# A change to a kernel

A Trainium2 kernel in raw Bass. Each change is traced through the code before it is run; then its result is given, and at the end why.

## The inputs

From the reference program:

~~~python
D_MODEL = 1024
BATCH = 1
SEQ = 512
DEPTH = 1
SSM_WIDTH = 512
SSM_GROUP = 16
SSM_GROUPS = SSM_WIDTH // SSM_GROUP
SSM_STATE = 64
DT_MIN = 1e-3
DT_MAX = 1e-1
N_HEADS = 8
HEAD_DIM = 64
ATTN_WIDTH = N_HEADS * HEAD_DIM
IDX_HEADS = 8
IDX_DIM = 64
TOPK_MAX = 256
Q_BLOCK = 128
N_EXPERTS = 64
TOP_K = 8
N_GROUPS = 8
TOPK_GROUPS = 4
EXPERT_DIM = 256
SHARED_DIM = 256
ROUTED_SCALE = 2.5
DISPATCH_BLOCK = 128
EPS = 1e-6
IN_SPLIT_SIZES = (SSM_WIDTH, ATTN_WIDTH, HEAD_DIM, HEAD_DIM, IDX_HEADS * IDX_DIM, IDX_DIM, IDX_HEADS, D_MODEL, D_MODEL)
IN_WIDTH = SSM_WIDTH + ATTN_WIDTH + 2 * HEAD_DIM + IDX_HEADS * IDX_DIM + IDX_DIM + IDX_HEADS + 2 * D_MODEL
kernel_name = "hybrid_s5_dsa_moe_adaln_block"
~~~

The reference program's inputs, by name, type and shape:

~~~text
x: float32 [1, 512, 1024]
c: float32 [1, 1024]
w_ada: float32 [1, 1024, 6144]
b_ada: float32 [1, 6144]
norm1_g: float32 [1, 1024]
w_in: float32 [1, 1024, 3784]
ssm_lambda_re: float32 [1, 32, 64]
ssm_lambda_im: float32 [1, 32, 64]
ssm_log_dt: float32 [1, 32]
ssm_b_re: float32 [1, 32, 64, 16]
ssm_b_im: float32 [1, 32, 64, 16]
ssm_c_re: float32 [1, 32, 16, 64]
ssm_c_im: float32 [1, 32, 16, 64]
ssm_d: float32 [1, 512]
ssm_w_glu: float32 [1, 512, 512]
ssm_b_glu: float32 [1, 512]
w_proj_ssm: float32 [1, 512, 1024]
w_proj_attn: float32 [1, 512, 1024]
w_out: float32 [1, 1024, 1024]
norm2_g: float32 [1, 1024]
w_router: float32 [1, 1024, 64]
router_bias: float32 [1, 64]
w_exp_gate: float32 [1, 64, 1024, 256]
w_exp_up: float32 [1, 64, 1024, 256]
w_exp_down: float32 [1, 64, 256, 1024]
w_sh_gate: float32 [1, 1024, 256]
w_sh_up: float32 [1, 1024, 256]
w_sh_down: float32 [1, 256, 1024]
norm_f_g: float32 [1024]
~~~

## The kernel

This version passes the check below. Parts that the changes do not touch are left out, as marked.

~~~python
import math
from contextlib import ExitStack
import concourse.bass as bass
from concourse import mybir
F32 = mybir.dt.float32
I32 = mybir.dt.int32
ALU = mybir.AluOpType
ACT = mybir.ActivationFunctionType
AX = mybir.AxisListType
P = 128
SEQ, DM = 512, 1024
TT, KD = SEQ // P, DM // P
G, GH, NS = 32, 16, 64
SW = G * GH
CH = 8
NC = SEQ // CH
NQ, QG = 4, G // 4
NH, HD = 8, 64
# ... lines 19 to 24 left out
MAGIC = 12582912.0
TWO_PI = 2 * math.pi
C1 = 6.28125
C2 = 1.9350051879882812e-03
C3 = TWO_PI - C1 - C2
SIN_MAX = 3.1415925
NB = 6
RING = 4
NEP = NE + RING
# ... lines 34 to 62 stand in the diff
    o += [("gs", d) for d in range(4, 8)] + [("ga", d) for d in range(4, 8)]
# ... lines 64 to 72 left out
for _g in ORDER:
    _v = _g[0] in BY_VECTOR or _g in (("sh", 2), ("sh", 3))
# ... lines 75 to 83 stand in the diff
LAST_USE = {("ssm", 0): ("ssm", 3), ("misc", 0): ("vw", 0), ("qi", 0): ("qiT", 3), ("q", 0): ("qT", 3),
# ... lines 85 to 87 left out
def a3(ap, n):
    return ap.rearrange("p (a b) -> p a b", a=n)
def build(nc, a, out):
    U2D = nc.dram_tensor("u2_rows", (SEQ, DM), F32, kind="Internal").ap()
    ACC = [nc.dram_tensor(f"expert_sum{n}", (SEQ + P, DM), F32, kind="Internal").ap() for n in range(2)]
    OVD = nc.dram_tensor("more_blocks", (MAXOV + 1, 3), I32, kind="Internal").ap()
    UD = nc.dram_tensor("u_ssm_rows", (SEQ, SW), F32, kind="Internal").ap()
    ctx = ExitStack()
    with ctx:
        def sb(name, shape, dt=F32):
            return ctx.enter_context(nc.sbuf_tensor(name, shape, dt))
        ring = sb("ring", [P, RING * 6144])
# ... lines 100 to 102 left out
        ADA = sb("ADA", [P, 6 * DM])
        uTs = sb("uTs", [P, KD * SEQ])
        uT = a3(uTs[:, :], KD)
        XT = sb("XT", [P, TT * DM])
        qT, qiT = a3(XT[:, 0:2048], 4), a3(XT[:, 2048:4096], 4)
        unat = a3(XT[:, 2048:4096], 4)
        yT, y2T = qiT, qT
        UB = sb("UB", [P, 4096])
        ut4 = a3(UB[:, :], TT)
        mixT = a3(UB[:, :], KD)
        kT = sb("kT", [P, SEQ])
        kiT = sb("kiT", [P, SEQ])
        vw = sb("vw", [P, TT, 72])
        GB = sb("GB", [P, DM])
# ... lines 117 to 119 left out
        iota = sb("iota", [P, SEQ])
# ... lines 121 to 123 left out
        sg, nsg = sm[:, 24:25], sm[:, 25:26]
        bglu = sm[:, 28:32]
# ... lines 126 to 132 left out
        dsk = sm[0:GH, 208:240]
        junk1, junkp = sm[:, 240:241], sm[:, 242:243]
# ... lines 135 to 143 stand in the diff
        def take(n):
# ... lines 145 to 152 stand in the diff
        Are, AimS = take(9 * G), take(9 * G)
        lam, dtb, th, m8 = take(64), take(32), take(32), take(32)
        E9, A9, N9 = score[:, 0:288], score[:, 288:576], score[:, 576:864]
        fcol = [score[:, 864 + 32 * n:896 + 32 * n] for n in range(5)]
        cn = a3(XT[:, 0:1024], 8)
        B1, B2 = XT[:, 1024:1536], XT[:, 1536:2048]
# ... lines 159 to 163 left out
        sab = a3(work[:, 6400:8448], 4)
        tmpv = work[:, 8448:8960]
        tmp2 = ADA[:, 0:512]
        sgb = a3(ADA[:, 0:2048], 4)
# ... lines 168 to 174 stand in the diff
                x_zero slot_hot list_done list_out x_tr x_out_s x_out_v gu_done g_silu h_ok hT_done hT_out expert_done
                y_out_s y_out_v ov_list ov_out ov_row ov_go ov_hot ov_ldone ov_idx ov_x ov_xt ov_xs ov_xv ov_gu
                ov_silu ov_h ov_ht ov_hts ov_y ov_yo ov_add all_added sums_joined fin_add fin_sq final out_done""".split():
            S[n] = ctx.enter_context(nc.semaphore(n))
# ... lines 179 to 184 stand in the diff
        def bank(g):
            return ps[ORDER[g] % NB]
        def done(eng, g):
            eng.wait_ge(S["group_done"], ORDER[g] + 1)
            return bank(g)
        def taken(eng, g):
            v, n = TAKEN_OUT[g]
            eng.wait_ge(S["out_vector" if v else "out_scalar"], n)
        def takes(ins, g):
            return ins.then_inc(S["out_vector" if TAKEN_OUT[g][0] else "out_scalar"], 1)
# ... lines 195 to 198 left out
        def arrived(eng, g):
            n = ITEMS[g]
            eng.wait_ge(s_in[n % 3], in_value[g])
            return strm[n % 3]
# ... lines 203 to 207 left out
        def bc(ap, n, axis):
            shape = list(ap.shape)
            return ap.unsqueeze(axis).broadcast_to(shape[:axis] + [n] + shape[axis:])
# ... lines 211 to 223 left out
        idx = sb("idx", [P, RING], I32)
# ... lines 225 to 240 left out
        gsm = scr[:, 2852:2856]
# ... lines 242 to 250 stand in the diff
            with eng.Fori(1, NE // RING - 1) as blk:
# ... lines 252 to 255 left out
        def is_first(blk, r):
            return isinstance(blk, int) and RING * blk + r == 0
# ... lines 258 to 263 stand in the diff
                n = ITEMS[g]
# ... lines 265 to 288 left out
                else:
# ... lines 290 to 304 stand in the diff
                def src(w):
# ... lines 306 to 337 left out
            for t in range(TT):
                sp.dma_start(XT[:, DM * t:DM * (t + 1)], ACC[0][P * t:P * (t + 1), :]).then_inc(sum_in[t], 16)
                sp.dma_start(ut4[:, t], ACC[1][P * t:P * (t + 1), :]).then_inc(sum_in[t], 16)
# ... lines 341 to 345 left out
        def _(pool):
            n_o = [0]
            E = nc.gpsimd
            def link(ins):
# ... lines 350 to 378 stand in the diff
            E.iota(pp1, [[1, 1]], base=1, channel_multiplier=1, allow_small_or_imprecise_dtypes=True)
            link(E.memset(ident[:], 0.0))
            E.affine_select(out=lower[:], in_=ones[:], compare_op=ALU.is_gt, fill=0.0, base=0,
                            pattern=[[1, P]], channel_multiplier=-1)
# ... lines 383 to 418 stand in the diff
            nr, den, fr, fi, t1 = fcol
# ... lines 420 to 443 left out
            E.tensor_tensor(Zb, Zb, T512, ALU.subtract).then_inc(S["b_ok"], 1)
            pool.wait_ge(S["b_ok"], 1)
# ... lines 446 to 452 left out
            def causal(i):
                pool.wait_ge(S["relu_free"], NH * i)
                d = sc_of[i][:, P * i:P * (i + 1)]
# ... lines 456 to 471 stand in the diff
                pool.wait_ge(S["ba_ok"], q + 1)
                taken(pool, ("cT", 3))
                tt(v4(CA), coef(X, 9, q), powers(Are, 0, 9, q))
                for lo, n in ((0, 4), (4, 4), (8, 1)):
# ... lines 476 to 478 left out
                    if lo < 8:
# ... lines 480 to 485 stand in the diff
                    last = E.tensor_tensor(v4(W2)[:, :, lo:lo + 4], v4(W2)[:, :, lo:lo + 4], v4(T512), ALU.add)
# ... lines 487 to 497 stand in the diff
            causal(1)
# ... lines 499 to 530 left out
            E.memset(XT[:, 0:2048], 0.0).then_inc(S["x_zero"], 1)
            pool.wait_ge(S["x_zero"], 1)
            def gather(par, col, s):
                pool.sem_inc(S["pool_turn"], 1)
                E.indirect_dma_start(xg[par], None, U2D, bass.IndirectOffsetOnAxis(idx[:, col:col + 1], 0),
                                     bounds_check=SEQ - 1, oob_is_err=False).then_inc(s, 16)
            def add(par, s):
# ... lines 538 to 543 stand in the diff
                pool.wait_ge(S["y_out_v"], e + 1)
# ... lines 545 to 582 left out
            for t in range(TT):
                pool.wait_ge(sum_in[t], 32)
                E.tensor_tensor(ut4[:, t], ut4[:, t], XT[:, DM * t:DM * (t + 1)], ALU.add).then_inc(S["sums_joined"], 1)
        @block.scalar
        def _(act):
            A = nc.scalar.activation
            n_o = [0]
            def link(ins):
# ... lines 591 to 597 stand in the diff
            A(dtb, dtb, ACT.Exp).then_inc(S["dt_exp"], 1)
# ... lines 599 to 602 left out
            A(junk1, ssq[:, 3:4], ACT.Copy).then_inc(S["squares"], 1)
            def root(c, count):
                act.wait_ge(S["inverse"], count)
                A(rstd[:, c], rstd[:, c], ACT.Sqrt).then_inc(S["root"], 1)
            act.wait_ge(S["angles"], 1)
            A(E9, E9, ACT.Exp)
            A(AimS, AimS, ACT.Sin)
            A(Are, Are, ACT.Sin).then_inc(S["sines"], 1)
            def out_copy(g, dst, width=512, func=ACT.Copy, view=None):
                b = done(act, g)
                src = b[:, 0:width] if view is None else view(b)
                takes(A(dst, src, func), g)
# ... lines 615 to 626 stand in the diff
                src = UB[0:NC, :].rearrange("c (s n) -> c s n", s=CH)[:, :, c0:c0 + GH * QG]
                A(uperm.rearrange("c (g s h) -> c s g h", g=QG, s=CH), src.rearrange("c s (g h) -> c s g h", g=QG),
                  ACT.Copy).then_inc(S["u_perm"], 1)
                out_copy(("uc", q), uc)
                Yv = UB[0:NC, :].rearrange("c (t g h) -> c g t h", t=CH, h=GH)
                for n in range(2):
                    g0 = QG * q + 4 * n
                    for g in range(4):
                        b = done(act, ("y", q, n))
                        ins = A(Yv[:, g0 + g], b[0:NC, P * g:P * (g + 1)].rearrange("c (t h) -> c t h", h=GH), ACT.Copy)
                    takes(ins, ("y", q, n))
            def indexer(i):
                w = P * (i + 1)
                for h in range(NH):
                    n = NH * (i - 1) + h
# ... lines 642 to 648 stand in the diff
                    out_copy(("uT", t, n), uT[:, 4 * n:4 * n + 4, P * t:P * (t + 1)], view=lambda b: a3(b[:, :], 4))
            for t in range(TT):
# ... lines 651 to 686 stand in the diff
                    n = NH * i + h
# ... lines 688 to 691 left out
                for h in range(NH):
                    if h + 1 < NH:
                        prob(h + 1)
                    n = NH * i + h
# ... lines 696 to 703 stand in the diff
                    act.wait_ge(S["y2_ok"], m - 1)
                takes(A(tb[m % 2], b[:], ACT.Sigmoid, bias=bglu[:, m:m + 1]), ("glu", m))
            act.wait_ge(S["mixed"], 4)
            for d in range(4, 8):
# ... lines 708 to 714 stand in the diff
                link(A(XT[:, 0:DM], H[:, t, :], ACT.Square, accum_out=ssq[:, t:t + 1]))
            A(junk1, ssq[:, 3:4], ACT.Copy).then_inc(S["squares"], 1)
# ... lines 717 to 725 left out
            act.dma_start(GB[:], a["norm_f_g"].rearrange("(a d) -> a d", a=1).broadcast_to((P, DM))).then_inc(S["norm_in"], 16)
            def copy_x(par, tr, count, s):
                act.wait_ge(tr, count)
                A(xgT[par][:, 0:4], a3(ps[1][:, :], 4), ACT.Copy).then_inc(s, 1)
# ... lines 730 to 760 left out
            for t in range(TT):
                act.wait_ge(S["fin_add"], t + 1)
                A(XT[:, DM * t:DM * (t + 1)], H[:, t, :], ACT.Square, accum_out=ssq[:, t:t + 1]).then_inc(S["fin_sq"], 1)
                root(slice(t, t + 1), 3 + t)
        @block.vector
        def _(dve):
            V = nc.vector
            n_o = [0]
            def link(ins):
                n_o[0] += 1
                ins.then_inc(S["vector_o"], 1)
                dve.wait_ge(S["vector_o"], n_o[0])
            def signal(ins, s, count):
                ins.then_inc(S[s], 1)
                dve.wait_ge(S[s], count)
# ... lines 776 to 787 stand in the diff
                part, j = n // 4, n % 4
                acc = ADA[:, 2048 * part:2048 * (part + 1)]
                for k in range(2):
                    ins = V.scalar_tensor_tensor(acc, slot[:, k], csil[:, 2 * j + k:2 * j + k + 1], acc, ALU.mult, ALU.add)
                    if k == 0:
                        link(ins)
                signal(ins, "ada_sum", n + 1)
            def ada_out(n):
                out(V.tensor_copy(ADA[:, 512 * n:512 * (n + 1)], done(dve, ("ada", n))[:]), ("ada", n))
            def rms_scale(c, count):
                link(V.tensor_scalar(var[:, c], ssq[:, c], 1.0 / DM, EPS, ALU.mult, ALU.add))
                V.reciprocal(rstd[:, c], var[:, c]).then_inc(S["inverse"], 1)
                dve.wait_ge(S["root"], count)
# ... lines 801 to 808 left out
            dve.wait_ge(S["norm_in"], 16)
# ... lines 810 to 832 stand in the diff
                takes(V.tensor_tensor(GV, b[:], SIN, ALU.mult), ("v2", q))
                taken(dve, ("v2", q))
                link(V.tensor_tensor(Vt, Vt, GV, ALU.add))
                link(V.tensor_tensor_scan(GV, D0, Vt, 0.0, ALU.mult, ALU.add))
# ... lines 837 to 842 stand in the diff
                    n = NH * (i - 1) + h
                    taken(dve, ("idx", i, h))
                    wcol = wis[:, i, h:h + 1]
                    if h == 0:
                        ins = V.tensor_scalar(sc_of[i], relu[:, n % 2, 0:w], wcol, None, ALU.mult)
                    else:
                        ins = V.scalar_tensor_tensor(sc_of[i], relu[:, n % 2, 0:w], wcol, sc_of[i], ALU.mult, ALU.add)
                    signal(ins, "relu_free", n + 1)
            def top_k(i, r0, r1):
                if r0 == 0:
                    dve.wait_ge(S["causal"], i)
# ... lines 854 to 882 stand in the diff
                link(V.tensor_tensor(Mb[i], Mb[i], sc_of[i], ALU.add))
            for i in range(TT):
# ... lines 885 to 895 left out
                dve.wait_ge(S["prob"], NH * (i + 1))
                link(V.reciprocal(rinv[:, hd], rsum[:, hd]))
                dve.wait_ge(S["av_done"], NH * (i + 1))
                if i:
                    done(dve, ("yaT", i - 1))
                V.tensor_tensor(a3(yat, NH), a3(ps[6 + i % 2][:, :], NH), bc(rinv[:, hd], HD, 2), ALU.mult).then_inc(S["y_att"], 1)
            for m in range(4):
                taken(dve, ("glu", m))
# ... lines 904 to 909 stand in the diff
                takes(V.tensor_tensor(mixT[:, d], b[:], sgb[:, d % 4], ALU.mult), ("ps", d))
# ... lines 911 to 921 left out
            dve.wait_ge(S["squares"], 2)
# ... lines 923 to 1070 left out
        def _(pe):
            mm = nc.tensor.matmul
            def tr(o, i):
                k = i.shape[0]
                return nc.tensor.transpose(o, i, ident[0:k, 0:k])
            def begin(g):
                n = ORDER[g]
                assert n == begun[0], (g, n, begun[0])
                begun[0] += 1
                if n >= NB:
                    taken(pe, AT[n - NB])
                return bank(g)
            def end(ins):
                ins.then_inc(S["group_done"], 1)
# ... lines 1085 to 1090 left out
            pe.wait_ge(S["consts"], 1)
            pe.wait_ge(S["lam_in"], 64)
# ... lines 1093 to 1103 stand in the diff
            def transposed_rows(name):
                for t in range(TT):
                    pe.wait_ge(S["u_tile" if name == "uT" else "u2_tile"], t + 1)
# ... lines 1107 to 1111 left out
            def projection_t(name, n, w, c0):
                ins = product((name, n), [(w[:, k, c0:c0 + P], uT[:, k]) for k in range(KD)])
                end(ins)
            def s5_build(q):
                pe.wait_ge(S["ba_ok"], q + 1)
                for n in range(2):
                    b = begin(("bT", q, n))
                    for g in range(4):
                        ins = tr(b[:, P * g:P * (g + 1)], BA[:, P * (4 * n + g):P * (4 * n + g + 1)])
                    end(ins)
                pe.wait_ge(S["ca_ok"], q + 1)
                for n in range(2):
# ... lines 1124 to 1129 stand in the diff
            def s5_apply(q):
                pe.wait_ge(S["u_perm"], q + 1)
# ... lines 1132 to 1147 left out
                end(ins)
# ... lines 1149 to 1154 stand in the diff
                        gg = 4 * n + g
# ... lines 1156 to 1160 left out
            def indexer(i):
                for h in range(NH):
                    o = 64 * (h % 2)
                    end(product(("idx", i, h), [(qiT[o:o + 64, h // 2, P * i:P * (i + 1)], kiT[o:o + 64, 0:P * (i + 1)])],
                                cols=P * (i + 1)))
# ... lines 1166 to 1168 left out
            taken(pe, ("uT", TT - 1, 1))
# ... lines 1170 to 1176 stand in the diff
            b = begin(("vw", 0))
            for t in range(TT):
# ... lines 1179 to 1208 stand in the diff
                b = begin(("yT", m))
# ... lines 1210 to 1216 stand in the diff
                def logits(h):
                    o = 64 * (h % 2)
                    end(product(("lg", i, h), [(qT[o:o + 64, h // 2, P * i:P * (i + 1)], kT[o:o + 64, 0:w_])], cols=w_))
                def values(h):
# ... lines 1221 to 1230 left out
                for h in range(NH):
# ... lines 1232 to 1235 left out
                    b = begin(("pT", i, h))
# ... lines 1237 to 1242 stand in the diff
                pe.wait_ge(S["y_att"], i + 1)
# ... lines 1244 to 1393 left out
~~~

## The check

Each version is built for the chip and then run in the instruction-level simulator with its race detector on. The run must end, and the outputs must be finite and agree with the reference within bounds. A version can fail by a data race, a semaphore race, a deadlock, NaN or inf, wrong values, a read of memory that it has not written, or a refusal by the build. The simulator fills memory that was never written with NaN and refuses most reads of bytes that still belong to an earlier tile.

## Change 1, to the kernel above

~~~diff
--- before.py
+++ after.py
@@ -34,29 +34,30 @@
 MAXOV = SEQ * EK // (P + 1)
 XB = SEQ // P - 1
 O_SSM, O_Q, O_K, O_V, O_QI, O_KI, O_WI, O_GS, O_GA = 0, 512, 1024, 1088, 1152, 1664, 1728, 1736, 2760
+FILL = [(2, 1), (2, 5), (3, 1), (3, 5)]
 def groups_in_order():
     def s5_build(q):
         return [("bT", q, n) for n in range(2)] + [("K", q, n) for n in range(2)]
     def s5_apply(q):
         return [("uc", q), ("v1", q), ("v2", q)] + [("y", q, n) for n in range(2)]
-    o = [("lam", 0)] + [("cT", j) for j in range(4)]
-    o += [("ada", n) for n in range(4)]
+    o = [("lam", 0)] + [("ada", n) for n in range(4)]
     o += [("uT", t, n) for t in range(TT) for n in range(2)]
-    o += [("ssm", t) for t in range(TT)]
-    o += s5_build(0) + [("kiT", 0), ("kT", 0), ("vw", 0)] + s5_apply(0)
-    o += [("qiT", m) for m in range(4)] + [("idx", 1, h) for h in range(NH)]
-    o += s5_build(1) + [("idx", 2, h) for h in range(NH)] + s5_apply(1)
-    o += [("idx", 3, h) for h in range(NH)]
-    o += s5_build(2) + [("qT", m) for m in range(4)] + s5_apply(2) + s5_build(3)
-    o += [("ada", n) for n in range(4, 12)]
-    o += [("gs", d) for d in range(4)] + s5_apply(3)
-    o += [("yT", m) for m in range(4)] + [("ga", d) for d in range(4)]
+    o += [("ssm", t) for t in range(TT)] + [("cT", j) for j in range(4)]
+    o += [("kiT", 0), ("kT", 0), ("vw", 0)] + [("qiT", m) for m in range(4)]
+    o += [("idx", 1, h) for h in range(NH)] + s5_build(0)
+    o += [("idx", 2, h) for h in range(NH)] + s5_apply(0) + s5_build(1)
+    o += [("idx", 3, h) for h in range(NH)] + s5_apply(1) + s5_build(2)
+    o += [("gs", d) for d in range(4)] + s5_apply(2) + s5_build(3)
+    o += [("ada", n) for n in range(4, 12)] + s5_apply(3)
+    o += [("qT", m) for m in range(4)] + [("yT", m) for m in range(4)]
     for i in range(TT):
         o += [("lg", i, 0), ("lg", i, 1)]
         for h in range(NH):
             if h + 2 < NH:
                 o.append(("lg", i, h + 2))
             o.append(("pT", i, h))
+            if (i, h) in FILL:
+                o.append(("ga", FILL.index((i, h))))
         o.append(("yaT", i))
     o += [("glu", m) for m in range(4)]
     o += [(n, d) for d in range(4) for n in ("ps", "pa")]
@@ -75,9 +76,9 @@
     TAKEN_OUT[_g] = (_v, 1 + sum(1 for v, _ in TAKEN_OUT.values() if v == _v))
 AT = {n: g for g, n in ORDER.items()}
 def stream_items():
-    o = [("A", n) for n in range(4)] + [("ssm", 0)] + [("A", n) for n in range(4, 6)] + [("misc", 0)]
-    o += [("A", n) for n in range(6, 9)] + [("qi", 0)] + [("A", n) for n in range(9, 12)] + [("q", 0)]
-    o += [("gs", 0), ("ga", 0), ("glu", 0), ("pp", 0), ("gs", 1), ("ga", 1), ("pp", 1)]
+    o = [("A", n) for n in range(4)] + [("ssm", 0), ("misc", 0), ("A", 4), ("qi", 0), ("A", 5), ("A", 6), ("gs", 0)]
+    o += [("A", n) for n in range(7, 12)] + [("q", 0), ("ga", 0)]
+    o += [("glu", 0), ("pp", 0), ("gs", 1), ("ga", 1), ("pp", 1)]
     o += [("out", 0), ("out", 1), ("sh", 0), ("shd", 0)]
     return o
 ITEMS = {g: n for n, g in enumerate(stream_items())}
@@ -135,9 +136,9 @@
         kd = sm[0:GH, 300:428]
         score = sb("score", [P, 1152])
         sc_of = {1: score[:, 0:256], 2: score[:, 256:640], 3: score[:, 640:1152]}
-        relu = a3(ADA[:, 0:1024], 2)
+        relu = a3(GB[:, :], 2)
         K16s = sb("K16s", [P, 1024])
-        K16 = K16s[0:GH, :]
+        K16 = K16s[64:64 + GH, :]
         uperm = K16s[0:NC, :]
         lamn = K16s[0:G, 0:256]
         at = [0]
@@ -145,8 +146,9 @@
             at[0] += n
             assert at[0] <= 12288
             return work[:, at[0] - n:at[0]]
-        BA, W1, CA, W2, W3 = take(1024), take(1024), take(1152), take(1024), take(1024)
-        uc, Vt = BA[:, 0:512], BA[:, 512:1024]
+        BA, W1, W2, W3 = take(1024), take(1024), take(1024), take(1024)
+        CAb = [take(1152), XT[:, 512:1664]]
+        uc, Vt = take(512), XT[:, 0:512]
         COS, SIN = take(512), take(512)
         Xb, Zb, X, Z = take(512), take(512), take(512), take(512)
         T512, D0, GV, GC, GS = take(512), take(512), take(512), take(512), take(512)
@@ -168,7 +170,7 @@
         ps = [ctx.enter_context(nc.psum_tensor(f"ps{b}", [P, 512], F32)) for b in range(8)]
         S = {}
         for n in """x_in c_in b_in norm_in lam_in ct_in bt_in dt_in dsk_in bglu_in bias_in consts ada_zero
-                c_silu dt_exp angles sines squares u_tile ada_sum pool_turn u_perm inverse root empties ov_em xz_ok b_ok ba_ok ca_ok w2_ok tables k_full toeplitz
+                c_silu dt_exp angles sines squares u_tile ada_sum pool_turn u_perm inverse root empties ov_em b_ok ba_ok ca_ok w2_ok phase_args phases zeros acc_zero scan_zero gates_ok toeplitz
                 u_rows u_chunks rotated relu_free causal dist t_max prob av_done y_att y2_ok mixed h_out
                 u2_tile u2_rows masks slots shared hbase heads
                 group_done out_scalar out_vector vector_o scalar_o pool_o
@@ -179,6 +181,7 @@
         y_added = [ctx.enter_context(nc.semaphore(f"y_added{n}")) for n in range(2)]
         ov_w = [ctx.enter_context(nc.semaphore(f"ov_weights{n}")) for n in range(2)]
         gathered = [ctx.enter_context(nc.semaphore(f"gathered{n}")) for n in range(2)]
+        b_in = [ctx.enter_context(nc.semaphore(f"b_in{n}")) for n in range(2)]
         sum_in = [ctx.enter_context(nc.semaphore(f"sum_in{t}")) for t in range(TT)]
         s_in = [ctx.enter_context(nc.semaphore(f"stream_in{s}")) for s in range(3)]
         w_in_sem = [ctx.enter_context(nc.semaphore(f"expert_in{s}")) for s in range(RING)]
@@ -242,9 +245,9 @@
         ovrow = sb("ovrow", [1, 3 * (MAXOV + 1) + 1], I32)
         ovi = sb("ovi", [P, 3], I32)
         assert MAXOV + 1 <= 32
-        ADD0 = 16 * (TT + 1)
         def added(eng, blk, r):
-            eng.wait_ge(y_added[r % 2], blk * (8 * RING) + (16 * (r // 2 + 1) + ADD0))
+            if not isinstance(blk, int) or RING * blk + r >= 0:
+                eng.wait_ge(y_added[r % 2], blk * (8 * RING) + 16 * (r // 2 + 1))
         def over_blocks(step, eng):
             for r in range(RING):
                 step(0, r)
@@ -258,6 +261,18 @@
         def follows(blk, r, n):
             return not isinstance(blk, int) or RING * blk + r + n < NE
         block = ctx.enter_context(nc.Block())
+        def reduce_angle(E, link, ang, n, t):
+            link(E.tensor_scalar(n, ang, 1.0 / TWO_PI, MAGIC, ALU.mult, ALU.add))
+            link(E.tensor_scalar(n, n, MAGIC, None, ALU.subtract))
+            for c in (C1, C2, C3):
+                link(E.tensor_scalar(t, n, c, None, ALU.mult))
+                link(E.tensor_tensor(ang, ang, t, ALU.subtract))
+        def sin_cos_args(E, link, ang, n, sin_arg, cos_arg):
+            link(E.tensor_scalar(cos_arg, ang, math.pi / 2, None, ALU.add))
+            link(E.tensor_scalar(n, cos_arg, math.pi, TWO_PI, ALU.is_gt, ALU.mult))
+            link(E.tensor_tensor(cos_arg, cos_arg, n, ALU.subtract))
+            link(E.tensor_scalar(cos_arg, cos_arg, SIN_MAX, -SIN_MAX, ALU.min, ALU.max))
+            return E.tensor_scalar(sin_arg, ang, SIN_MAX, -SIN_MAX, ALU.min, ALU.max)
         @block.sync
         def _(sp):
             def load(g):
@@ -290,15 +305,22 @@
                     sp.dma_start(a3(slot[:, 0:2048], 2), rows(a["w_sh_down"][0])).then_inc(s, 16)
                     sp.dma_start(a3(slot[:, 2048:2560], 8), rows(a["w_router"][0])).then_inc(s, 16)
             sp.dma_start(c_in, a["c"][0].rearrange("(p k) -> p k", k=KD)).then_inc(S["c_in"], 16)
-            sp.wait_ge(S["ada_zero"], 1)
-            sp.dma_start(ADA[0:1, :], a["b_ada"][0:1, :]).then_inc(S["b_in"], 16)
             for g in ITEMS:
-                if g == ("A", 6):
+                if g == ("misc", 0):
+                    sp.wait_ge(S["zeros"], 1)
+                    for j in range(TT + 1):
+                        for n in range(2):
+                            sp.dma_start(ACC[n][P * j:P * (j + 1), :], W3).then_inc(S["acc_zero"], 16)
+                if g == ("A", 5):
                     sp.wait_ge(S["u_rows"], 16 * TT)
                     for s in range(CH):
                         sp.dma_start(UB[0:NC, 512 * (7 - s):512 * (8 - s)],
                                      UD.rearrange("(c s) n -> c s n", s=CH)[:, s, :]).then_inc(S["u_chunks"], 16)
                 load(g)
+                if g[0] == "A" and g[1] < 2:
+                    c = slice(0, 2 * DM) if g[1] == 0 else slice(2 * DM, 6 * DM)
+                    sp.wait_ge(S["ada_zero"], g[1] + 1)
+                    sp.dma_start(ADA[0:1, c], a["b_ada"][0:1, c]).then_inc(b_in[g[1]], 16)
                 if g == ("A", 1):
                     sp.dma_start(H[:], a["x"][0].rearrange("(t p) d -> p t d", p=P)).then_inc(S["x_in"], 16)
             def expert(r, blk):
@@ -350,29 +372,10 @@
                 n_o[0] += 1
                 ins.then_inc(S["pool_o"], 1)
                 pool.wait_ge(S["pool_o"], n_o[0])
-            E.memset(ADA[:], 0.0).then_inc(S["ada_zero"], 1)
-            for j, w in enumerate(("ssm_lambda_re", "ssm_lambda_im")):
-                for half in range(2):
-                    pool.dma_start(lamn[:, P * j + 64 * half:P * j + 64 * half + 64], a[w][0]).then_inc(S["lam_in"], 16)
-            pool.dma_start(dtb, a["ssm_log_dt"][0:1, :].broadcast_to((P, G))).then_inc(S["dt_in"], 16)
-            for j in range(4):
-                for n, pair in enumerate((("ssm_c_re", "ssm_c_im"), ("ssm_c_im", "ssm_c_re"))):
-                    for half, w in enumerate(pair):
-                        pool.dma_start(cn[:, 2 * j + n, 64 * half:64 * half + 64],
-                                       a[w][0, 8 * j:8 * j + 8].rearrange("g h p -> (g h) p")).then_inc(S["ct_in"], 16)
-            for dst, pair in ((B1, ("ssm_b_re", "ssm_b_im")), (B2, ("ssm_b_im", "ssm_b_re"))):
-                for half, w in enumerate(pair):
-                    pool.dma_start(a3(dst, G)[64 * half:64 * half + 64], a[w][0].rearrange("g p h -> p g h")).then_inc(S["bt_in"], 16)
-            with nc.allow_non_contiguous_dma(reason="1024 values in all"):
-                pool.dma_start(dsk, a["ssm_d"][0].rearrange("(g h) -> h g", h=GH)).then_inc(S["dsk_in"], 16)
-                pool.dma_start(bglu, a["ssm_b_glu"][0].rearrange("(m p) -> p m", p=P)).then_inc(S["bglu_in"], 16)
             link(E.memset(ones[:], 1.0))
             E.affine_select(out=sg, in_=ones[:, 0:1], compare_op=ALU.is_gt, fill=-1.0, base=64, pattern=[[0, 1]], channel_multiplier=-1)
             E.affine_select(out=nsg, in_=ones[:, 0:1], compare_op=ALU.is_ge, fill=-1.0, base=-64, pattern=[[0, 1]], channel_multiplier=1)
-            E.memset(W3, 0.0)
-            E.memset(GC, 0.0)
-            E.memset(GS, 0.0)
-            E.memset(UB[:, 0:DM], 0.0)
+            E.memset(W3, 0.0).then_inc(S["zeros"], 1)
             E.iota(iota[:], [[1, SEQ]], base=0, channel_multiplier=0, allow_small_or_imprecise_dtypes=True)
             E.iota(tokid, [[P, TT]], base=0, channel_multiplier=1, allow_small_or_imprecise_dtypes=True)
             E.iota(dummy, [[1, 1]], base=SEQ, channel_multiplier=1, allow_small_or_imprecise_dtypes=True)
@@ -383,36 +386,23 @@
             E.affine_select(out=ident[:], in_=ident[:], compare_op=ALU.not_equal, fill=1.0, base=0,
                             pattern=[[-1, P]], channel_multiplier=1).then_inc(S["consts"], 1)
             pool.wait_ge(S["consts"], 1)
-            for j in range(TT + 1):
-                for n in range(2):
-                    pool.dma_start(ACC[n][P * j:P * (j + 1), :], UB[:, 0:DM]).then_inc(y_added[n], 16)
+            E.memset(GC, 0.0)
+            E.memset(GS, 0.0).then_inc(S["scan_zero"], 1)
             lr, li = lam[:, 0:32], lam[:, 32:64]
             taken(pool, ("lam", 0))
             pool.wait_ge(S["dt_exp"], 1)
-            def reduce_angle(ang, n, t):
-                link(E.tensor_scalar(n, ang, 1.0 / TWO_PI, MAGIC, ALU.mult, ALU.add))
-                link(E.tensor_scalar(n, n, MAGIC, None, ALU.subtract))
-                for c in (C1, C2, C3):
-                    link(E.tensor_scalar(t, n, c, None, ALU.mult))
-                    link(E.tensor_tensor(ang, ang, t, ALU.subtract))
-            def sin_cos(ang, n, sin_arg, cos_arg, k):
-                link(E.tensor_scalar(cos_arg, ang, math.pi / 2, None, ALU.add))
-                link(E.tensor_scalar(n, cos_arg, math.pi, TWO_PI, ALU.is_gt, ALU.mult))
-                link(E.tensor_tensor(cos_arg, cos_arg, n, ALU.subtract))
-                link(E.tensor_scalar(cos_arg, cos_arg, SIN_MAX, -SIN_MAX, ALU.min, ALU.max))
-                E.tensor_scalar(sin_arg, ang, SIN_MAX, -SIN_MAX, ALU.min, ALU.max).then_inc(S["angles"], 1)
-                pool.wait_ge(S["sines"], k)
             def tt(o, x, y, op=ALU.mult):
                 link(E.tensor_tensor(o, x, y, op))
             tt(m8, lr, dtb)
             tt(th, li, dtb)
-            reduce_angle(th, N9[:, 0:32], T512[:, 0:32])
+            reduce_angle(E, link, th, N9[:, 0:32], T512[:, 0:32])
             tau = bc(iota[:, 0:9], G, 2)
             tt(a3(E9, 9), tau, bc(m8, 9, 1))
             tt(a3(A9, 9), tau, bc(th, 9, 1))
-            reduce_angle(A9, N9, T512[:, 0:288])
+            reduce_angle(E, link, A9, N9, T512[:, 0:288])
             link(E.tensor_copy(th, A9[:, 256:288]))
-            sin_cos(A9, N9, AimS, Are, 1)
+            sin_cos_args(E, link, A9, N9, AimS, Are).then_inc(S["angles"], 1)
+            pool.wait_ge(S["sines"], 1)
             tt(Are, Are, E9)
             tt(AimS, AimS, E9)
             link(E.tensor_copy(m8, E9[:, 256:288]))
@@ -456,16 +446,13 @@
                 E.affine_select(out=d, in_=d, compare_op=ALU.is_ge, fill=MASKED, base=0,
                                 pattern=[[-1, P]], channel_multiplier=1).then_inc(S["causal"], 1)
             def s5_tables(q):
+                CA = CAb[q % 2]
                 if q:
-                    pool.wait_ge(S["rotated"], q)
-                tt(a3(D0, QG), bc(iota[:, 0:NC], QG, 1), bc(th[:, QG * q:QG * (q + 1)], NC, 2))
-                reduce_angle(D0, SIN, COS)
-                sin_cos(D0, T512, SIN, COS, 2 + q)
-                link(E.tensor_scalar(SIN, SIN, sg, None, ALU.mult))
-                link(E.tensor_copy(a3(D0, QG), bc(m8[:, QG * q:QG * (q + 1)], NC, 2)))
-                E.memset(a3(D0, QG)[:, :, 0:1], 0.0).then_inc(S["tables"], 1)
-                if q:
-                    taken(pool, ("y", q - 1, 1))
+                    taken(pool, ("bT", q - 1, 1))
+                if q > 1:
+                    taken(pool, ("y", q - 2, 1))
+                if q == 1:
+                    taken(pool, ("cT", 3))
                 tt(v4(BA), coef(Xb, 8, q), powers(Are, 0, 8, q))
                 tt(v4(CA[:, 0:1024]), coef(Zb, 8, q), powers(AimS, 0, 8, q))
                 E.tensor_tensor(BA, BA, CA[:, 0:1024], ALU.add).then_inc(S["ba_ok"], 1)
@@ -480,6 +467,8 @@
                         link(last)
                 last.then_inc(S["ca_ok"], 1)
                 pool.wait_ge(S["ca_ok"], q + 1)
+                if q:
+                    taken(pool, ("y", q - 1, 1))
                 tt(v4(W2), coef(Z, 8, q), powers(Are, 1, 8, q))
                 for lo in (0, 4):
                     tt(v4(T512), coef(X, 4, q), powers(AimS, lo + 1, 4, q))
@@ -487,11 +476,6 @@
                     if lo == 0:
                         link(last)
                 last.then_inc(S["w2_ok"], 1)
-                pool.wait_ge(S["k_full"], q + 1)
-                for j in range(CH):
-                    s = CH - 1 - j
-                    pool.dma_start(a3(W3, QG)[GH * j:GH * (j + 1), :, GH * s:P],
-                                   a3(K16, QG)[:, :, 0:GH * (CH - s)]).then_inc(S["toeplitz"], 16)
                 pool.wait_ge(S["w2_ok"], q + 1)
             s5_tables(0)
             s5_tables(1)
@@ -538,6 +522,7 @@
                 pool.sem_inc(S["pool_turn"], 1)
                 E.indirect_dma_start(ACC[par], bass.IndirectOffsetOnAxis(adx[:, par:par + 1], 0), ye[par], None,
                                      compute_op=ALU.add, bounds_check=SEQ + P - 1).then_inc(s, 16)
+            pool.wait_ge(S["acc_zero"], 32 * (TT + 1))
             def add_expert(blk, r):
                 e = blk * RING + r
                 pool.wait_ge(S["y_out_s"], e + 1)
@@ -591,7 +576,22 @@
                 n_o[0] += 1
                 ins.then_inc(S["scalar_o"], 1)
                 act.wait_ge(S["scalar_o"], n_o[0])
+            for j, w in enumerate(("ssm_lambda_re", "ssm_lambda_im")):
+                for half in range(2):
+                    act.dma_start(lamn[:, P * j + 64 * half:P * j + 64 * half + 64], a[w][0]).then_inc(S["lam_in"], 16)
+            act.dma_start(dtb, a["ssm_log_dt"][0:1, :].broadcast_to((P, G))).then_inc(S["dt_in"], 16)
             act.dma_start(GB[:], a["norm1_g"][0:1, :].broadcast_to((P, DM))).then_inc(S["norm_in"], 16)
+            for j in range(4):
+                for n, pair in enumerate((("ssm_c_re", "ssm_c_im"), ("ssm_c_im", "ssm_c_re"))):
+                    for half, w in enumerate(pair):
+                        act.dma_start(cn[:, 2 * j + n, 64 * half:64 * half + 64],
+                                       a[w][0, 8 * j:8 * j + 8].rearrange("g h p -> (g h) p")).then_inc(S["ct_in"], 16)
+            for dst, pair in ((B1, ("ssm_b_re", "ssm_b_im")), (B2, ("ssm_b_im", "ssm_b_re"))):
+                for half, w in enumerate(pair):
+                    act.dma_start(a3(dst, G)[64 * half:64 * half + 64], a[w][0].rearrange("g p h -> p g h")).then_inc(S["bt_in"], 16)
+            with nc.allow_non_contiguous_dma(reason="1024 values in all"):
+                act.dma_start(dsk, a["ssm_d"][0].rearrange("(g h) -> h g", h=GH)).then_inc(S["dsk_in"], 16)
+                act.dma_start(bglu, a["ssm_b_glu"][0].rearrange("(m p) -> p m", p=P)).then_inc(S["bglu_in"], 16)
             act.wait_ge(S["c_in"], 16)
             A(csil, c_in, ACT.Silu).then_inc(S["c_silu"], 1)
             act.wait_ge(S["dt_in"], 16)
@@ -615,12 +615,18 @@
             def s5_build(q):
                 for n in range(2):
                     out_copy(("bT", q, n), W1[:, 512 * n:512 * (n + 1)])
+                taken(act, ("K", q, 1))
+                if q == 0:
+                    act.wait_ge(S["acc_zero"], 32 * (TT + 1))
+                for j in range(CH):
+                    s = CH - 1 - j
+                    act.dma_start(a3(W3, QG)[GH * j:GH * (j + 1), :, GH * s:P],
+                                  a3(K16, QG)[:, :, 0:GH * (CH - s)]).then_inc(S["toeplitz"], 16)
             def phases(q):
-                act.wait_ge(S["angles"], 2 + q)
+                act.wait_ge(S["phase_args"], q + 1)
                 A(SIN, SIN, ACT.Sin)
-                A(COS, COS, ACT.Sin).then_inc(S["sines"], 1)
+                A(COS, COS, ACT.Sin).then_inc(S["phases"], 1)
             def s5_apply(q):
-                act.wait_ge(S["toeplitz"], 16 * CH * (q + 1))
                 if q == 0:
                     act.wait_ge(S["u_chunks"], 16 * CH)
                 c0 = GH * QG * q
@@ -642,7 +648,6 @@
                     if n >= 2:
                         act.wait_ge(S["relu_free"], n - 1)
                     out_copy(("idx", i, h), relu[:, n % 2, 0:w], w, ACT.Relu)
-            phases(0)
             root(slice(0, TT), 1)
             for t in range(TT):
                 for n in range(2):
@@ -651,36 +656,34 @@
                 out_copy(("ssm", t), unat[:, t, :])
                 taken(act, ("ssm", t))
                 act.dma_start(UD[P * t:P * (t + 1), :], unat[:, t, :]).then_inc(S["u_rows"], 16)
-            s5_build(0)
             out_copy(("kiT", 0), kiT[:])
             out_copy(("kT", 0), kT[:])
             out_copy(("vw", 0), vw[:], view=lambda b: a3(b[:, 0:288], 4))
-            s5_apply(0)
             act.wait_ge(S["u_rows"], 16 * TT)
             for m in range(4):
                 out_copy(("qiT", m), qiT[:, m, :])
+            act.wait_ge(S["u_tile"], TT)
+            phases(0)
             indexer(1)
+            s5_build(0)
+            indexer(2)
+            s5_apply(0)
             phases(1)
             s5_build(1)
-            indexer(2)
+            indexer(3)
             s5_apply(1)
-            indexer(3)
             phases(2)
             s5_build(2)
-            act.wait_ge(S["b_ok"], 1)
-            for m in range(4):
-                out_copy(("qT", m), qT[:, m, :])
+            for d in range(4):
+                out_copy(("gs", d), sgb[:, d, :], func=ACT.Sigmoid)
             s5_apply(2)
             phases(3)
             s5_build(3)
-            act.wait_ge(S["relu_free"], 3 * NH)
-            for d in range(4):
-                out_copy(("gs", d), sgb[:, d, :], func=ACT.Sigmoid)
             s5_apply(3)
             for m in range(4):
+                out_copy(("qT", m), qT[:, m, :])
+            for m in range(4):
                 out_copy(("yT", m), yT[:, m, :], func=ACT.Gelu_apprx_tanh)
-            for d in range(4):
-                out_copy(("ga", d), sab[:, d, :], func=ACT.Sigmoid)
             for i in range(TT):
                 w = P * (i + 1)
                 def prob(h):
@@ -696,8 +699,13 @@
                     if n >= 2:
                         act.wait_ge(S["av_done"], n - 1)
                     out_copy(("pT", i, h), pTb[n % 2][:, 0:w], w)
+                    if (i, h) in FILL:
+                        d = FILL.index((i, h))
+                        out_copy(("ga", d), sab[:, d, :])
                 out_copy(("yaT", i), yaT[:, :, P * i:P * (i + 1)], view=lambda b: a3(b[:, :], 4))
             act.wait_ge(S["bglu_in"], 16)
+            taken(act, ("ga", 3))
+            A(sab, sab, ACT.Sigmoid).then_inc(S["gates_ok"], 1)
             for m in range(4):
                 b = done(act, ("glu", m))
                 if m >= 2:
@@ -708,7 +716,7 @@
                 out_copy(("gs", d), sgb[:, d - 4, :], func=ACT.Sigmoid)
             for d in range(4, 8):
                 out_copy(("ga", d), sab[:, d - 4, :], func=ACT.Sigmoid)
-            act.wait_ge(S["u_tile"], TT)
+            act.wait_ge(S["relu_free"], 3 * NH)
             act.dma_start(GB[:], a["norm2_g"][0:1, :].broadcast_to((P, DM))).then_inc(S["norm_in"], 16)
             for t in range(TT):
                 act.wait_ge(S["h_out"], 4 + t + 1)
@@ -776,12 +784,9 @@
             def out(ins, g):
                 takes(ins, g)
                 taken(dve, g)
-            dve.wait_ge(S["consts"], 1)
-            for j in range(4):
-                b = done(dve, ("cT", j))
-                V.tensor_scalar(X[:, P * j:P * (j + 1)], b[:, 0:P], sg, None, ALU.mult)
-                takes(V.tensor_scalar(Z[:, P * j:P * (j + 1)], b[:, P:2 * P], nsg, None, ALU.mult), ("cT", j))
-            dve.wait_ge(S["b_in"], 16)
+            V.memset(ADA[:, 0:2 * DM], 0.0).then_inc(S["ada_zero"], 1)
+            V.memset(ADA[:, 2 * DM:6 * DM], 0.0).then_inc(S["ada_zero"], 1)
+            dve.wait_ge(b_in[0], 16)
             dve.wait_ge(S["c_silu"], 1)
             def ada_piece(n):
                 slot = a3(arrived(dve, ("A", n)), 2)
@@ -810,23 +815,24 @@
             link(V.scalar_tensor_tensor(ADA[:, DM:2 * DM], ADA[:, DM:2 * DM], 1.0, GB[:], ALU.add, ALU.mult))
             dve.wait_ge(S["squares"], 1)
             rms_scale(slice(0, TT), 1)
-            for n in range(2):
-                dve.wait_ge(y_added[n], ADD0)
             for t in range(TT):
                 link(V.scalar_tensor_tensor(ut4[:, t], H[:, t], rstd[:, t:t + 1], ADA[:, DM:2 * DM], ALU.mult, ALU.mult))
                 signal(V.tensor_tensor(ut4[:, t], ut4[:, t], ADA[:, 0:DM], ALU.add), "u_tile", t + 1)
             def s5_kernel(q):
                 if q:
                     dve.wait_ge(S["toeplitz"], 16 * CH * q)
-                for n in range(2):
-                    b = done(dve, ("K", q, n))
-                    out(V.tensor_copy(K16[:, 512 * n:512 * (n + 1)], b[0:GH, :]), ("K", q, n))
                 dve.wait_ge(S["dsk_in"], 16)
                 link(V.tensor_tensor(a3(kd, QG), bc(ident[0:GH, 0:GH], QG, 1), bc(dsk[:, QG * q:QG * (q + 1)], GH, 2), ALU.mult))
-                d = a3(K16, QG)[:, :, 0:GH]
-                V.tensor_tensor(d, d, a3(kd, QG), ALU.add).then_inc(S["k_full"], 1)
+                for n in range(2):
+                    b = a3(done(dve, ("K", q, n))[0:GH, :], 4)
+                    k = a3(K16[:, 512 * n:512 * (n + 1)], 4)
+                    V.tensor_copy(k[:, :, GH:P], b[:, :, GH:P])
+                    out(V.tensor_tensor(k[:, :, 0:GH], b[:, :, 0:GH], a3(kd, QG)[:, 4 * n:4 * n + 4], ALU.add), ("K", q, n))
             def s5_scan(q):
-                dve.wait_ge(S["tables"], q + 1)
+                dve.wait_ge(S["phases"], q + 1)
+                V.tensor_scalar(SIN, SIN, sg, None, ALU.mult)
+                link(V.tensor_copy(a3(D0, QG), bc(m8[:, QG * q:QG * (q + 1)], NC, 2)))
+                link(V.memset(a3(D0, QG)[:, :, 0:1], 0.0))
                 b = done(dve, ("v1", q))
                 takes(V.tensor_tensor(Vt, b[:], COS, ALU.mult), ("v1", q))
                 b = done(dve, ("v2", q))
@@ -837,6 +843,11 @@
                 g3 = a3(GV, QG)[:, :, 0:NC - 1]
                 V.tensor_tensor(a3(GC, QG)[:, :, 1:NC], g3, a3(COS, QG)[:, :, 0:NC - 1], ALU.mult)
                 V.tensor_tensor(a3(GS, QG)[:, :, 1:NC], g3, a3(SIN, QG)[:, :, 0:NC - 1], ALU.mult).then_inc(S["rotated"], 1)
+            def s5_phases(q):
+                dve.wait_ge(S["b_ok"], 1)
+                link(V.tensor_tensor(a3(D0, QG), bc(iota[:, 0:NC], QG, 1), bc(th[:, QG * q:QG * (q + 1)], NC, 2), ALU.mult))
+                reduce_angle(V, link, D0, SIN, COS)
+                signal(sin_cos_args(V, link, D0, GV, SIN, COS), "phase_args", q + 1)
             def index_scores(i):
                 w = P * (i + 1)
                 for h in range(NH):
@@ -854,29 +865,42 @@
                 for _ in range(r0, r1):
                     link(V.max(top8, sc_of[i]))
                     link(V.match_replace(sc_of[i], top8, sc_of[i], TAKEN))
-            for n in range(4, 8):
-                ada_piece(n)
-            s5_kernel(0)
+            dve.wait_ge(S["consts"], 1)
+            for j in range(4):
+                b = done(dve, ("cT", j))
+                V.tensor_scalar(X[:, P * j:P * (j + 1)], b[:, 0:P], sg, None, ALU.mult)
+                takes(V.tensor_scalar(Z[:, P * j:P * (j + 1)], b[:, P:2 * P], nsg, None, ALU.mult), ("cT", j))
+            dve.wait_ge(b_in[1], 16)
+            dve.wait_ge(S["scan_zero"], 1)
+            ada_piece(4)
             taken(dve, ("vw", 0))
             link(V.tensor_scalar(wis, vw[:, :, HD:HD + NH], float(NH * 64) ** -0.5, None, ALU.mult))
+            s5_phases(0)
+            ada_piece(5)
+            ada_piece(6)
+            index_scores(1)
+            s5_kernel(0)
+            index_scores(2)
             s5_scan(0)
-            for n in range(8, 12):
+            s5_phases(1)
+            s5_kernel(1)
+            index_scores(3)
+            s5_scan(1)
+            s5_phases(2)
+            s5_kernel(2)
+            ada_piece(7)
+            ada_piece(8)
+            top_k(1, 0, 16)
+            s5_scan(2)
+            s5_phases(3)
+            s5_kernel(3)
+            for n in range(9, 12):
                 ada_piece(n)
-            index_scores(1)
-            s5_kernel(1)
-            index_scores(2)
-            s5_scan(1)
-            top_k(1, 0, 16)
-            index_scores(3)
-            s5_kernel(2)
-            top_k(2, 0, 16)
-            s5_scan(2)
-            s5_kernel(3)
             for n in range(4, 12):
                 ada_out(n)
-            top_k(3, 0, 8)
             s5_scan(3)
-            top_k(3, 8, 16)
+            top_k(2, 0, 16)
+            top_k(3, 0, 16)
             for i in range(1, TT):
                 dve.wait_ge(S["dist"], i + 1)
                 link(V.tensor_scalar(sc_of[i], sc_of[i], LIM, MASKED, ALU.is_gt, ALU.mult))
@@ -904,6 +928,7 @@
                 done(dve, ("glu", 3))
                 V.tensor_tensor(y2T[:, m, :].rearrange("p (c t) -> p t c", t=CH), a3(yT[:, m, :], CH), a3(tb[m % 2], CH),
                                 ALU.mult).then_inc(S["y2_ok"], 1)
+            dve.wait_ge(S["gates_ok"], 1)
             for d in range(KD):
                 taken(dve, ("ga", d))
                 b = done(dve, ("ps", d))
@@ -1093,11 +1118,6 @@
             b = begin(("lam", 0))
             tr(b[:, 0:32], lamn[:, 0:P])
             end(tr(b[:, 32:64], lamn[:, P:2 * P]))
-            pe.wait_ge(S["ct_in"], 256)
-            for j in range(4):
-                b = begin(("cT", j))
-                tr(b[:, 0:P], cn[:, 2 * j])
-                end(tr(b[:, P:2 * P], cn[:, 2 * j + 1]))
             def ada(n):
                 pe.wait_ge(S["ada_sum"], 4 * (n // 4 + 1))
                 end(product(("ada", n), [(ones[:], ADA[:, 512 * n:512 * (n + 1)])]))
@@ -1124,6 +1144,7 @@
                     b = begin(("K", q, n))
                     for g in range(4):
                         gg = 4 * n + g
+                        CA = CAb[q % 2]
                         ins = mm(b[0:GH, P * g:P * (g + 1)], Xb[:, GH * (QG * q + gg):GH * (QG * q + gg + 1)],
                                  CA[:, 144 * gg:144 * gg + P], start=True, stop=True)
                     end(ins)
@@ -1149,6 +1170,7 @@
                 pe.wait_ge(S["rotated"], q + 1)
                 pe.wait_ge(S["w2_ok"], q + 1)
                 pe.wait_ge(S["toeplitz"], 16 * CH * (q + 1))
+                CA = CAb[q % 2]
                 for n in range(2):
                     b = begin(("y", q, n))
                     for g in range(4):
@@ -1170,7 +1192,11 @@
             w = a3(arrived(pe, ("ssm", 0)), 8)
             for t in range(TT):
                 end(product(("ssm", t), [(uT[:, k, P * t:P * (t + 1)], w[:, k]) for k in range(KD)]))
-            s5_build(0)
+            pe.wait_ge(S["ct_in"], 256)
+            for j in range(4):
+                b = begin(("cT", j))
+                tr(b[:, 0:P], cn[:, 2 * j])
+                end(tr(b[:, P:2 * P], cn[:, 2 * j + 1]))
             w = a3(arrived(pe, ("misc", 0))[:, 0:8 * 328], 8)
             projection_t("kiT", 0, w, 0)
             projection_t("kT", 0, w, P)
@@ -1179,30 +1205,31 @@
                 for k in range(KD):
                     ins = mm(b[:, 72 * t:72 * (t + 1)], uT[:, k, P * t:P * (t + 1)], w[:, k, 256:328], start=(k == 0), stop=(k == KD - 1))
             end(ins)
-            s5_apply(0)
             w = a3(arrived(pe, ("qi", 0)), 8)
             for m in range(4):
                 projection_t("qiT", m, w, P * m)
             taken(pe, ("qiT", 3))
+            def gates(name, half):
+                w = a3(arrived(pe, (name, half)), 8)
+                for d in range(4):
+                    projection_t(name, 4 * half + d, w, P * d)
             indexer(1)
+            s5_build(0)
+            indexer(2)
+            s5_apply(0)
             s5_build(1)
-            indexer(2)
+            indexer(3)
             s5_apply(1)
-            indexer(3)
             s5_build(2)
-            w = a3(arrived(pe, ("q", 0)), 8)
-            for m in range(4):
-                projection_t("qT", m, w, P * m)
+            gates("gs", 0)
             s5_apply(2)
             s5_build(3)
             for n in range(4, 12):
                 ada(n)
-            def gates(name, half):
-                w = a3(arrived(pe, (name, half)), 8)
-                for d in range(4):
-                    projection_t(name, 4 * half + d, w, P * d)
-            gates("gs", 0)
             s5_apply(3)
+            w = a3(arrived(pe, ("q", 0)), 8)
+            for m in range(4):
+                projection_t("qT", m, w, P * m)
             taken(pe, ("y", NQ - 1, 1))
             yv = UB[0:NC, :].rearrange("c (t n) -> c t n", t=CH)
             for m in range(4):
@@ -1210,7 +1237,6 @@
                 for t in range(CH):
                     ins = tr(b[:, NC * t:NC * (t + 1)], yv[:, t, P * m:P * (m + 1)])
                 end(ins)
-            gates("ga", 0)
             taken(pe, ("qT", 3))
             for i in range(TT):
                 w_ = P * (i + 1)
@@ -1237,6 +1263,9 @@
                     for s in range(i + 1):
                         ins = tr(b[:, P * s:P * (s + 1)], tb[n % 3][:, P * s:P * (s + 1)])
                     end(ins)
+                    if (i, h) in FILL:
+                        d = FILL.index((i, h))
+                        projection_t("ga", d, a3(arrived(pe, ("ga", 0)), 8), P * d)
                     if h:
                         values(h - 1)
                 values(NH - 1)
~~~

### Trace

1. Hunks in order.
- Group order: `cT` after `ssm`, `s5_build` and `s5_apply` later, `qT` after `s5_apply(3)`, `ga` 0..3 inside attention through `FILL`.
- Stream order: new `ITEMS`.
- Buffers: `relu` in `GB`, `K16` at partitions 64..79, `CAb` two-deep with one copy in `XT`, `Vt` in `XT`, own `uc`.
- Semaphores: `phase_args phases zeros acc_zero scan_zero gates_ok`, list `b_in`; `xz_ok tables k_full` leave.
- `added` loses `ADD0`; the angle helpers are shared.
- Sync: zeroes `ACC` from `W3`, splits the bias load.
- Pool: loses loads, phase tables and Toeplitz DMAs. Scalar gains the loads and Toeplitz DMAs. Vector gains the phases and a fused K copy. PE is reordered.

2. Space in `work`. BA, W1, W2, W3 end at 4096, CAb[0] at 5248, uc at 5760, COS/SIN at 6784, Xb..Z at 8832, T512..GS at 11392, Are/AimS at 11968, and lam/dtb/th/m8 at 12128. This is within 12288. `sab` at 6400..8448 now covers SIN, Xb, Zb, X and part of Z. Its first write is `out_copy(("ga", 0), ...)`, after a PE group behind `("y",3,1)`, which waited `rotated` 4 and `w2_ok` 4. All readers are finished. Lines 159-163, which place the attention buffers, are left out.

3. `XT`. cn is 0..1023, B1 1024..1535, B2 1536..2047; Vt is 0..511 and CAb[1] 512..1663. Does Vt overwrite cn before the `cT` transposes? Vt's first write follows `done(dve, ("v1", 0))`, and PE issues `cT` earlier; matmuls complete in order. CAb[1] is first written at q=1 after `taken(pool, ("cT", 3))`, and Pool's reads of B1 and B2 precede its own `b_ok` wait. qT is copied after `done` of a group that follows y(3) on PE, and y(3) waited on `rotated` 4. The three uses are ordered.

4. CA rotation. q=0 uses work, q=1 XT, q=2 work after `taken(pool, ("y", q - 2, 1))` = y(0), q=3 XT after y(1). PE picks `CAb[q % 2]` in both K and y. CA is also scratch for BA, but that write follows the same waits. BA is guarded by `taken(pool, ("bT", q - 1, 1))`, and W2 by `("y", q - 1, 1)`. Each reuse has its reader's count.

5. K16. `uperm` occupies `K16s[0:64]`, `lamn` rows 0..31, `K16` rows 64..79: `K16` is disjoint from both, so dropping the scalar Toeplitz wait before `uperm` costs nothing. The fused add takes one PSUM input and one SBUF input (`kd`, partition 0) and writes SBUF at 64. Only one tensor comes from PSUM, as the Trainium skill's page on PSUM requires, and there is no pair of SBUF inputs in different quadrants. Shapes are [16,4,16] on both inputs and the output. The two column ranges 0..15 and 16..127 fill each 128 block.

6. Toeplitz on scalar. `taken(act, ("K", q, 1))` follows Vector's second add; the unsignalled copies are earlier on that FIFO engine. Vector rewrites K16 only after `toeplitz` 128*q, the full count of eight DMAs. W3 at q>0 was read by y(q-1), which scalar has already copied out. At q=0 scalar waits `acc_zero` 32*5 = 160, and sync issues ten DMAs of 16 = 160. PE waits `toeplitz` 16*CH*(q+1) before y. Reads and writes are covered.

7. `added`. Formerly the base 80 came from five zeroing DMAs per parity, now moved to `acc_zero`. Expert 0 waits 16 on parity 0, expert 3 waits 32 on parity 1, and block 1 adds 32. Two adds per parity per block give exactly that. Negative experts are skipped by `RING * blk + r >= 0`. Pool waits all 160 before adding to ACC.

8. Vector phases. `s5_phases(0)` reads iota and th after `b_ok`; Pool links th before that. It uses SIN, COS and GV as scratch. Does q+1 overwrite SIN while scan q still reads it? Both are on Vector, with linked instructions between. GV is read by the GC and GS products only, and PE reads GC/GS, not GV. Scalar waits `phase_args` q+1 and Vector waits `phases` q+1. SIN times `sg` has no link, but two later linked instructions complete before SIN is read, on an in-order engine. D0 is overwritten with m8 after the angle has been consumed. GC for q is written after v1(q), behind y(q-1) on PE. GC/GS zeros are waited through `scan_zero`.

9. ADA and GB. Vector zeroes two parts; sync waits `ada_zero` 1 or 2 and loads row 0; Vector waits `b_in[0]` before pieces 0..3 and `b_in[1]` before piece 4. `relu` in GB: the last norm1 read precedes `u_tile`, and scalar waits `act.wait_ge(S["u_tile"], TT)` before indexer(1). The norm2 load waits `relu_free` 24. `sgb` in ADA 0..2047 follows the same `u_tile` wait.

10. Stream of three slots. A4 reuses A3's slot, qi ssm's, A5 misc's, A6 A4's, gs0 qi's, A7 A5's, A8 A6's, A9 gs0's, A10 A7's, A11 A8's, q A9's, ga0 A10's, glu A11's. Can A9 deadlock, needing gs 3? Scalar copies gs after s5_build(2), which needs K(2,1) from Vector's `s5_kernel(2)`, before pieces 7 and 8; piece 9 comes later. No cycle. A5 needs `u_rows`, which depends only on ssm.

11. Engine order. Vector's takes run ada0-3, cT, K0, v0, K1, v1, K2, v2, K3, ada4-11, v3, as in ORDER. Scalar's run uT, ssm, kiT/kT/vw, qiT, idx1, bT0, idx2, apply0, bT1, idx3, apply1, bT2, gs, apply2, bT3, apply3, qT, yT, as in ORDER. PE follows the same sequence. Scalar's phases(0) waits on Vector, which waits `b_ok`; Pool needs only `sines`, issued by scalar earlier. Phases(1) precedes s5_build(1) on scalar; Vector does scan(0), phases(1), then kernel(1). It closes, also for q=3. Pool lines 499-530 are left out; with `causal` behind `relu_free` 8, 16, 24, no printed line forms a cycle.

12. FILL gates. PE issues ga after pT and before values; scalar copies pT then ga, the same order. An additional group only moves the n-6 reuse to older groups. The in-place Sigmoid over `sab` follows `taken(act, ("ga", 3))`, and Vector waits `gates_ok`. The second half is rewritten after `mixed` 4.

13. Weighing. No fault is found in the printed lines. The riskiest access is CAb[1] and Vt inside XT, closed by `taken(pool, ("cT", 3))` and by qT standing behind y(3) on PE. What remains open is the left-out placement of attention buffers in a `work` that has shifted, and left-out Pool lines. The forecast is a pass.

Verdict before the run: it passes the check (chance of passing: 75 in 100).

### Result

The version passed the check.

## Why change 1 passed

A near version failed with a data race:

~~~text
RaceCondition: Single-core race (core 0)
WRITE(ring) without proper synchronization with prior op WRITE(ring) which is DVE instruction #82, but this WRITE is only synchronized with DVE instructions through #80.
Prior Instruction I-1861 : DVE TensorCopy out=[dt.float32@ring_set+21632:[[24576, 128], [1, 512]]] in=[dt.float32@ring_set+24384:[[24576, 128], [1, 8], [0, 64]]] 
Current Instruction I-1862 : DVE Memset out=[dt.float32@ring_set+21632:[[24576, 128], [64, 8]]] mode=Const constant=0  update:S[vector_o]++1
~~~

From that version to this one (the hunks that bear on the fault; 5 others are left out):

~~~diff
--- before.py
+++ after.py
@@ -829,9 +829,8 @@
                     V.tensor_copy(k[:, :, GH:P], b[:, :, GH:P])
                     out(V.tensor_tensor(k[:, :, 0:GH], b[:, :, 0:GH], a3(kd, QG)[:, 4 * n:4 * n + 4], ALU.add), ("K", q, n))
-                V.tensor_copy(junk1[0:1], kd[0:1, 0:1]).then_inc(S["k_full"], 1)
             def s5_scan(q):
                 dve.wait_ge(S["phases"], q + 1)
                 V.tensor_scalar(SIN, SIN, sg, None, ALU.mult)
-                V.tensor_copy(a3(D0, QG), bc(m8[:, QG * q:QG * (q + 1)], NC, 2))
+                link(V.tensor_copy(a3(D0, QG), bc(m8[:, QG * q:QG * (q + 1)], NC, 2)))
                 link(V.memset(a3(D0, QG)[:, :, 0:1], 0.0))
                 b = done(dve, ("v1", q))
~~~

The easiest place to break was `D0` in `s5_scan`, where Vector now builds the decay table itself. The `tensor_copy` of `m8` fills 512 columns, and the memset then zeroes 8 of them, stride 64. `link` around the copy makes Vector wait on `vector_o` before the memset.

The near version had the same copy without `link`. Its message names the pair: I-1861, the TensorCopy, and I-1862, the Memset, both at `ring_set+21632`. The Memset was synchronized with DVE only through #80, while the copy is #82. The source, at 24384, lies 2752 further on, which is `m8` (12096) less `D0` (9344) by the `take` sums. If the copy landed last, the zeros that stop `tensor_tensor_scan` carrying across groups would be lost (not run).

The deciding rule comes from the message: queue order alone does not order two overlapping Vector writes. The Trainium skill's page on the Vector engine measures the related hazard, a same-engine read after write left stale without a semaphore; it states no write-after-write case.

The other line in the printed diff, the removed `k_full` copy in `s5_kernel`, is not named by the message; five further hunks are left out.

On a chip. No chip run of this version is shown, and a pass in the simulator leaves that open.

The trace in hindsight. The forecast was right. No step tested the decisive pair: step 8 passes over `D0` with "overwritten with m8 after the angle has been consumed" and credits "two later linked instructions" only to SIN. Step 13 ranks `CAb[1]` and `Vt` as riskiest, not this table.

Step 8, "GV is read by the GC and GS products only": false; `V.tensor_tensor(Vt, Vt, GV, ALU.add)` reads it too, with a `link`.

Step 11, "Pool needs only `sines`": false; Pool also waits on `taken(pool, ("lam", 0))` and `dt_exp`, both issued earlier.

Step 12, "An additional group only moves the n-6 reuse to older groups": false; for the six groups right behind an inserted group, `AT[n - NB]` names a newer group, and the wait becomes tighter.

Step 2, "covers SIN": inexact; SIN is 6272..6784 and `sab` begins at 6400, so only part of SIN is covered.

The counts 160, 128*q, 12128 and the stream slots recount correctly. Steps 2, 11 and 13 left doubts on unprinted lines; the pass settles them for the simulator.

To carry over. When a table built by a copy and then a partial memset moves to Vector, check that the copy is waited on before the memset, since the checker does not accept queue order for overlapping Vector writes.
